# A change to a kernel

A Trainium2 kernel in raw Bass. Each change is traced through the code before it is run; then its result is given, and at the end why.

## The inputs

From the reference program:

~~~python
D_MODEL = 1024
BATCH = 1
SEQ = 256
DEPTH = 2
DEC_BATCH = 8
DEC_SEQ = 1
PAST_LEN = 2048
PAGE_SIZE = 128
SSD_HEADS = 16
SSD_HEAD_DIM = 64
SSD_INNER = SSD_HEADS * SSD_HEAD_DIM
SSD_GROUPS = 2
SSD_STATE = 128
SSD_CONV_DIM = SSD_INNER + 2 * SSD_GROUPS * SSD_STATE
CONV_WIDTH = 4
CHUNK = 128
LRU_HEADS = 16
LRU_BLOCK = 64
LRU_WIDTH = LRU_HEADS * LRU_BLOCK
LRU_C = 8.0
MIX_WIDTH = SSD_INNER + LRU_WIDTH
IN_WIDTH = SSD_INNER + SSD_CONV_DIM + SSD_HEADS + 2 * LRU_WIDTH
D_FF = 2816
N_EXPERTS = 8
TOP_K = 2
D_FF_EXPERT = 3584
N_DENSE = (DEPTH + 1) // 2
N_MOE = DEPTH // 2
EPS = 1e-6
kernel_name = "hymba_ssd_rglru_moe_step"
~~~

The reference program's inputs, by name, type and shape:

~~~text
x_prompt: float32 [1, 256, 1024]
x_sample: float32 [8, 1, 1024]
state_ssd: float32 [2, 8, 16, 64, 128]
state_ssd_conv: float32 [2, 8, 3, 1536]
state_lru: float32 [2, 8, 1024]
state_lru_conv: float32 [2, 8, 3, 1024]
ln_mix: float32 [2, 1024]
w_in: float32 [2, 1024, 4624]
ssd_conv_w: float32 [2, 4, 1536]
ssd_conv_b: float32 [2, 1536]
ssd_dt_bias: float32 [2, 16]
ssd_A_log: float32 [2, 16]
ssd_D: float32 [2, 16]
ssd_norm: float32 [2, 1024]
lru_conv_w: float32 [2, 4, 1024]
lru_conv_b: float32 [2, 1024]
lru_w_a: float32 [2, 16, 64, 64]
lru_b_a: float32 [2, 1024]
lru_w_x: float32 [2, 16, 64, 64]
lru_b_x: float32 [2, 1024]
lru_lambda: float32 [2, 1024]
lru_norm: float32 [2, 1024]
w_out: float32 [2, 2048, 1024]
ln_ffn: float32 [2, 1024]
ffn_w_gate: float32 [1, 1024, 2816]
ffn_w_up: float32 [1, 1024, 2816]
ffn_w_down: float32 [1, 2816, 1024]
moe_w_router: float32 [1, 1024, 8]
moe_w_gate: float32 [1, 8, 1024, 3584]
moe_w_up: float32 [1, 8, 1024, 3584]
moe_w_down: float32 [1, 8, 3584, 1024]
ln_final: float32 [1024]
~~~

## The kernel

This version passes the check below. Parts that the changes do not touch are left out, as marked.

~~~python
from contextlib import ExitStack
import concourse.bass as bass
from concourse import mybir
P = 128
F32 = mybir.dt.float32
F32R = mybir.dt.float32r
I32 = mybir.dt.int32
ALU = mybir.AluOpType
ACT = mybir.ActivationFunctionType
AX = mybir.AxisListType
LAYERS = 2
D = 1024
KD = D // P
TP, NB = 256, 8
T = TP + NB
Q = 128
NC = TP // Q
HEADS, HD, GROUPS, NS = 16, 64, 2, 128
CW = 4
XBC = 1536 // P
XT = 1024 // P
# ... lines 22 to 32 left out
SLOTS = P - NB
# ... lines 34 to 51 left out
    def add(self, bank, *name):
        assert name not in self.where, name
        self.where[name] = (bank, self.count[bank])
        self.count[bank] += 1
BA, BB, BN, Q0, Q1, Q2, Q3, Q4 = range(8)
SCAL_TILE = 4
XL_FIRST = 3
# ... lines 59 to 83 stand in the diff
        pl.add(Q0 + i, "par", i)
    for l in range(LAYERS):
        pl.add(BN, "ln_mix", l)
# ... lines 87 to 89 left out
        for m in range(XT):
            tile("xl", l, m)
            if m == SCAL_TILE:
                pl.add(Q0, "scal", l)
        for c in range(NC):
            for h in range(2):
# ... lines 96 to 101 stand in the diff
        for i in range(5):
# ... lines 103 to 130 stand in the diff
        for m in range(KD):
            tile("out", l, m)
        pl.add(BN, "ln_ffn", l)
# ... lines 134 to 191 left out
def trunk(nc, a, o):
    with ExitStack() as ctx:
        def sb(name, shape, dt=F32):
            return ctx.enter_context(nc.sbuf_tensor(name, shape, dt))
        def sem(name):
            return ctx.enter_context(nc.semaphore(name))
        bank = [ctx.enter_context(nc.psum_tensor(f"bank{i}", [P, 512], F32)) for i in range(8)]
        ident = sb("ident", [P, P])
        ones = sb("ones", [P, P])
        mean_d = sb("mean_d", [P, P])
        mean_g = sb("mean_g", [P, P])
        causal = sb("causal", [P, P])
        before = sb("before", [P, P])
# ... lines 205 to 211 stand in the diff
        dt_bias = sb("dt_bias", [HEADS, LAYERS])
        a_neg = sb("a_neg", [HEADS, LAYERS])
        d_skip = sb("d_skip", [HEADS, LAYERS])
        decay8 = sb("decay8", [P, LAYERS, XT])
        ndecay8 = sb("ndecay8", [P, LAYERS, XT])
# ... lines 217 to 221 left out
        dts = sb("dts", [HEADS, 6, T])
        DT, DTA, CUM, DEC, WDEC = 4, 5, 0, 1, 2
        sdt = sb("sdt", [HEADS, 2 * NB + 1])
        diag = sb("diag", [HEADS, HEADS])
        tok = sb("tok", [P, 7, HEADS])
# ... lines 227 to 234 stand in the diff
        arena = mixer_ctx.enter_context(nc.sbuf_tensor("arena", [P, 27200], F32))
        hn = mixer_ctx.enter_context(nc.sbuf_tensor("hn", [P, KD, T], F32))
        gate_w = mixer_ctx.enter_context(nc.sbuf_tensor("gate_w", [P, 2, XT, P], F32))
        xT = mixer_ctx.enter_context(nc.sbuf_tensor("xT", [P, KD, T], F32))
        at = [0]
        space = [arena]
        def carve(*shape):
            n = 1
            for s in shape:
                n *= s
            ap = space[0][:, at[0]:at[0] + n]
            at[0] += n
            names = "abcd"[:len(shape)]
            if len(shape) == 1:
                return ap
            return ap.rearrange(f"p ({' '.join(names)}) -> p {' '.join(names)}",
# ... lines 251 to 256 stand in the diff
        xlraw_at = at[0]
        xlraw = carve(XT, T + 3)
        at[0] = xlraw_at
        ig = carve(XT, T)
        at[0] = xlraw_at
        stf = carve(XT, NS)
        at[0] = xlraw_at + XT * (T + 3)
# ... lines 264 to 270 left out
        at[0] = ygl_at
# ... lines 272 to 276 left out
        at[0] = dtxe_at
# ... lines 278 to 280 left out
        at[0] = r_at
        crow = carve(XBC * P)
        at[0] = r_at + XT * T
        th_at = at[0]
        th = carve(XT, T)
        at[0] = th_at
# ... lines 287 to 295 stand in the diff
        at[0] = dtxe_at
# ... lines 297 to 319 left out
        at[0] = 0
# ... lines 321 to 353 left out
        consts_ready = sem("consts_ready")
        zeroed = sem("zeroed")
        par_landed = [sem(f"par_landed{l}") for l in range(LAYERS)]
# ... lines 357 to 361 left out
        st_landed = [sem(f"st_landed{i}") for i in range(2)]
        st_stored = [sem(f"st_stored{i}") for i in range(2)]
# ... lines 364 to 369 left out
        xc_ready = sem("xc_ready")
# ... lines 371 to 380 left out
        lru_exp = sem("lru_exp")
# ... lines 382 to 393 stand in the diff
        final_out = sem("final_out")
# ... lines 395 to 429 left out
        y_out = sem("y_out")
# ... lines 431 to 438 stand in the diff
                  for k in ("w_in", "w_out", "ffn_w_gate", "ffn_w_up", "ffn_w_down")}
# ... lines 440 to 462 left out
        def unit_used(eng, j):
            if j in HALVES:
                eng.wait_ge(half_used, HALVES.index(j) + 1)
            else:
                b, n = fill(*UNITS[SPLIT[j]][5])
                eng.wait_ge(full[b], n + 1)
        def landed(eng, j):
            u = SPLIT[j]
            s, n = slot_of_unit(u), UNITS[u][3] * UNITS[u][6]
            eng.wait_ge(w_landed[s], 16 * (sum(slot_of_unit(x) == s for x in range(u)) + 1))
            return wring[:, s, 0:n], fw[j % FSLOTS][0][:, 0:n], fw[j % FSLOTS][1][:, 0:n]
        def ffn_region_free(eng):
# ... lines 475 to 487 stand in the diff
            eng.dma_start(x_in[0:NB, 2, :], a["x_sample"].rearrange("b a d -> (b a) d")).then_inc(x_landed, 16)
        def load_parameters(eng, l):
            np_loads = 0
            def rows(view, tile, r0, n):
                nonlocal np_loads
                eng.dma_start(par_in[r0:r0 + n, tile, :], view).then_inc(par_landed[l], 16)
# ... lines 494 to 512 left out
        def _(sp):
            load_parameters(sp, 0)
            for i, (w, l, k0, kn, c, last, cols) in enumerate(UNITS):
                if i - RING in SPLIT:
                    sp.wait_ge(flo_ready, SPLIT.index(i - RING) + 1)
# ... lines 518 to 551 left out
        def _(pool):
            nc.gpsimd.memset(ident[:, :], 0.0).then_inc(pool_step, 1)
            nc.gpsimd.memset(mean_d[:, :], 1.0 / D).then_inc(consts_ready, 1)
            pool.wait_ge(pool_step, 1)
            nc.gpsimd.affine_select(out=ident[:, :], in_=ident[:, :], compare_op=ALU.not_equal, fill=1.0, base=0,
                                    pattern=[[-1, P]], channel_multiplier=1).then_inc(consts_ready, 1)
            nc.gpsimd.memset(eps[:, :], EPS).then_inc(consts_ready, 1)
            for dst, name in ((dt_bias, "ssd_dt_bias"), (a_neg, "ssd_A_log"), (d_skip, "ssd_D")):
                pool.dma_start(dst[:, :], a[name].rearrange("l h -> h l"), allow_slow_non_contiguous=True).then_inc(heads_landed, 16)
            nc.gpsimd.memset(ones[:, :], 1.0).then_inc(pool_step, 1)
            nc.gpsimd.memset(low_index[:, :, :], 1.0).then_inc(pool_step, 1)
            nc.gpsimd.memset(valid[:, :], 1.0).then_inc(pool_step, 1)
            nc.gpsimd.memset(gate_w[:, :, :, :], 0.0).then_inc(zeroed, 1)
            pool.wait_ge(pool_step, 4)
            for dst, src, op, fill_with, base, pattern, mult in (
                    (causal[:, :], ones[:, :], ALU.is_ge, 0.0, 0, [[1, P]], -1),
                    (before[:, :], ones[:, :], ALU.is_gt, 0.0, 0, [[1, P]], -1),
                    (low_index[:, :, :], low_index[:, :, :], ALU.is_gt, 0.0, 0, [[1, NE], [-1, NE]], 0),
                    (valid[:, 2:3], valid[:, 2:3], ALU.is_ge, 0.0, NB - P, [[0, 1]], 1)):
                nc.gpsimd.affine_select(out=dst, in_=src, compare_op=op, fill=fill_with, base=base,
                                        pattern=pattern, channel_multiplier=mult).then_inc(consts_ready, 1)
            nc.gpsimd.memset(mean_g[:, :], 1.0 / 512).then_inc(consts_ready, 1)
            pool.dma_start(w_router[:, :, :], a["moe_w_router"][0].rearrange("(k p) e -> p k e", p=P)
                           ).then_inc(heads_landed, 16)
# ... lines 576 to 584 stand in the diff
                    pool.wait_ge(full[b], n + 1)
# ... lines 586 to 598 left out
                for q in range(2):
# ... lines 600 to 605 stand in the diff
                pool.dma_start(conv_p[l, 0], crow[0:3, :]).then_inc(rows_out, 16)
# ... lines 607 to 609 left out
                for i in range(2):
                    b, n = fill("final", l, i)
# ... lines 612 to 641 stand in the diff
                pool.dma_start(lru_p[l], hrow[0:1, :]).then_inc(hrows_out, 16)
# ... lines 643 to 649 left out
            pool.wait_ge(hrows_out, LAYERS * 32)
# ... lines 651 to 654 left out
            for i, t in enumerate((2, 0, 1)):
# ... lines 656 to 658 left out
                else:
                    pool.dma_start(o[1].rearrange("b a d -> (b a) d"), outt[P - NB:P, 2, :]).then_inc(y_out, 16)
            pool.wait_ge(y_out, 48)
            pool.wait_ge(copies_out, 32)
            pool.wait_ge(rows_out, LAYERS * 64)
            pool.wait_ge(final_out, LAYERS * 16)
            pool.wait_ge(hrows_out, LAYERS * 32)
            for q in range(2):
                pool.wait_ge(st_stored[q], LAYERS * 64)
        @block.tensor
        def _(pe):
            def begin(*name):
                b, n = fill(*name)
                if n:
                    pe.wait_ge(evac[b], n)
                return bank[b]
            def done(ins, *name):
                ins.then_inc(full[fill(*name)[0]], 1)
            def evacuated(*name):
                b, n = fill(*name)
                pe.wait_ge(evac[b], n + 1)
            def mm(out, lhsT, rhs, start=True, stop=True):
                return nc.tensor.matmul(out, lhsT, rhs, start=start, stop=stop)
# ... lines 682 to 703 left out
            def split_product(out, j, k0, k_tiles, x_hi, x_lo, col0, hi_ready=None, lo_ready=None):
# ... lines 705 to 708 left out
                for kk in range(kn):
                    if hi_ready:
                        hi_ready(k0 + kk)
                    mm(out[:, 0:T], hi[:, kk], x_hi[:, row0 + kk], start=k0 + kk == 0, stop=False)
                    mm(out[:, 0:T], lo[:, kk], x_hi[:, row0 + kk], start=False, stop=False)
                for kk in range(kn):
                    if lo_ready:
# ... lines 716 to 727 stand in the diff
                    ready(i)
                    ins = mm(out[:, 0:T], weight, s, start=i == 0, stop=i == len(squares) - 1)
                done(ins, *name)
            pe.wait_ge(consts_ready, 3)
# ... lines 732 to 744 left out
            for m in range(KD):
# ... lines 746 to 749 left out
                done(ins, "x", m)
                if m >= SQUARES_BEHIND:
                    add_square(m - SQUARES_BEHIND)
            flip_parameters(0)
            for m in range(KD - SQUARES_BEHIND, KD):
                ins = add_square(m)
            done(ins, "ln_mix", 0)
            pe.wait_ge(consts_ready, 8)
            for l in range(LAYERS):
                if l:
                    mean_square(("ln_mix", l), mean_d[:, :], [sq[:, m] for m in range(KD)],
                                lambda i: pe.wait_ge(sq_ready, 16 * l + i + 1))
# ... lines 762 to 788 left out
                pe.wait_ge(xc_ready, 13 * l + 13)
# ... lines 790 to 800 left out
                done(ins, "btok", l)
                out = begin("cb", l)
                for c in range(NC):
                    for g in range(GROUPS):
                        i = 2 * c + g
# ... lines 806 to 811 stand in the diff
                        out = begin("state", l, c, g)
                        done(mm(out[:, :], btok[:, c, g, :], dtxe[:, c, 8 * g:8 * g + 8, :]), "state", l, c, g)
                for i in range(5):
                    out = begin("rows", l, i)
                    src = raw if i < 3 else xlraw
                    for q in range(4):
                        m = 4 * i + q if i < 3 else 4 * (i - 3) + q
                        ins = flip(out[0:11, q * P:(q + 1) * P], src[:, m, TP:TP + 11])
                    done(ins, "rows", l, i)
                for i in range(2):
                    out = begin("final", l, i)
                    evacuated("state", l, 1, i)
# ... lines 824 to 830 stand in the diff
                    done(mm(out[:, :], xc[:, XT + 2 + g, Q:2 * Q], ht0[:, 512 * g:512 * g + 512]), "inter", l, g)
                for m in range(XT):
                    project(("z", l, m), l, m, "z", lambda k: hn[:, k], KD)
                    out = begin("cum", l, m)
                    for i in range(2):
                        h = 2 * m + i
# ... lines 837 to 844 stand in the diff
                        for mt in range(XT):
                            for i, kind in enumerate(("ga", "gx")):
                                out = begin(kind, l, mt)
# ... lines 848 to 855 stand in the diff
                        for i in range(4):
                            out = begin("yT", l, i)
# ... lines 858 to 867 left out
                            done(ins, "yT", l, i)
                    if m == HROWS_AT:
                        pe.wait_ge(h_ready, l + 1)
                        for i in range(2):
                            out = begin("hrows", l, i)
# ... lines 873 to 878 stand in the diff
                    mean_square(("ssd_norm", l, g), mean_g[:, :], [xc[:, 4 * g + i] for i in range(4)],
# ... lines 880 to 1040 left out
        def _(act):
            def filled(*name):
                b, n = fill(*name)
                act.wait_ge(full[b], n + 1)
                return bank[b]
            def evacd(ins, *name):
                ins.then_inc(evac[fill(*name)[0]], 1)
            def evacuated(*name):
                b, n = fill(*name)
                act.wait_ge(evac[b], n + 1)
            def f(out, in_, fn=ACT.Copy, **kw):
                return nc.scalar.activation(out, in_, fn, **kw)
            def rms(name, i):
                out = filled(*name)
                evacd(f(rs[:, i, :], out[:, 0:T], ACT.Sqrt, bias=eps[:, :]), *name)
# ... lines 1056 to 1070 stand in the diff
                evacuated("x", m)
                f(sq[:, m], xT[:, m], ACT.Square).then_inc(sq_ready, 1)
            for l in range(LAYERS):
                rms(("ln_mix", l), 0)
                for m in range(XBC + 1):
                    if m < XBC:
                        evacd(f(raw[:, m, 3:], filled("xbc", l, m)[:, 0:T]), "xbc", l, m)
                    if m > 0:
                        act.wait_ge(conv_ready, 22 * l + m)
                        f(xc[:, m - 1, 0:TP], xc[:, m - 1, 0:TP], ACT.Silu).then_inc(xc_ready, 1)
# ... lines 1081 to 1089 left out
                f(xc[:, :, TP:T], xc[:, :, TP:T], ACT.Silu).then_inc(xc_ready, 1)
# ... lines 1091 to 1097 left out
                for c in range(NC):
                    f(dts[:, DEC, c * Q:(c + 1) * Q], dts[:, CUM, c * Q:(c + 1) * Q], ACT.Exp, scale=-1.0,
                      bias=dts[:, CUM, (c + 1) * Q - 1:(c + 1) * Q])
                f(sdt[:, 0:NB], dts[:, DTA, TP:T], ACT.Exp)
                f(dts[:, 3, 0:1], dts[:, CUM, TP - 1:TP], ACT.Exp).then_inc(dec_ready, 1)
                for m in range(XL_FIRST, XT):
                    evacd(f(xlraw[:, m, 3:], filled("xl", l, m)[:, 0:T]), "xl", l, m)
# ... lines 1105 to 1110 stand in the diff
                    out = filled("rows", l, i)
                    dst = crow[0:11, 512 * i:512 * i + 512] if i < 3 else lrow[0:11, 512 * (i - 3):512 * (i - 3) + 512]
                    evacd(f(dst, out[0:11, :]), "rows", l, i)
                for i in range(2):
                    evacd(f(stf[:, 4 * i:4 * i + 4, :].rearrange("p m n -> p (m n)"), filled("final", l, i)[:, :]),
                          "final", l, i)
                for m in range(XT + 1):
                    if m < XT:
                        evacd(f(ysz[:, m, :], filled("z", l, m)[:, 0:T]), "z", l, m)
# ... lines 1120 to 1127 stand in the diff
                        for mt in range(XT):
                            evacd(f(rg[:, mt, :], filled("ga", l, mt)[:, 0:T], ACT.Sigmoid, bias=col(l, PA, "b_a", mt)),
                                  "ga", l, mt)
                            evacd(f(ig[:, mt, :], filled("gx", l, mt)[:, 0:T], ACT.Sigmoid, bias=col(l, PA, "b_x", mt)),
# ... lines 1132 to 1134 left out
                    if 0 <= m - LRU_EXP_AT < XT // 2:
# ... lines 1136 to 1138 left out
                        for mt in pair:
                            f(rg[:, mt, :], rg[:, mt, :], ACT.Exp, scale=decay8[:, l, mt:mt + 1]).then_inc(lru_exp, 1)
                for i in range(2):
                    evacuated("z", l, XT - 1 - i)
# ... lines 1143 to 1150 stand in the diff
                    if m == HROWS_AT:
                        high_weights(OUT[l][0])
                        for i in range(2):
                            out = filled("hrows", l, i)
# ... lines 1155 to 1227 left out
            act.wait_ge(hrows_out, LAYERS * 32)
            for q in range(2):
                act.wait_ge(st_stored[q], LAYERS * 64)
            for p in range(SPLITS):
                split(0, p, first=True)
            act.wait_ge(hn_ready, 16 * LAYERS)
# ... lines 1234 to 1290 left out
        def _(dve):
            steps = [0]
            V = nc.vector
            def link(ins):
                steps[0] += 1
                ins.then_inc(dve_step, 1)
                dve.wait_ge(dve_step, steps[0])
            def filled(*name):
                b, n = fill(*name)
                dve.wait_ge(full[b], n + 1)
                return bank[b]
            def evacd(ins, *name):
                ins.then_inc(evac[fill(*name)[0]], 1)
            def evacuated(*name):
                b, n = fill(*name)
                dve.wait_ge(evac[b], n + 1)
            def stt(out, in0, scalar, in1, op0=ALU.mult, op1=ALU.add):
                return V.scalar_tensor_tensor(out=out, in0=in0, scalar=scalar, in1=in1, op0=op0, op1=op1)
            def tt(out, in0, in1, op):
                return V.tensor_tensor(out, in0, in1, op)
            def over(ap, *shape):
                return ap.unsqueeze(len(ap.shape)).broadcast_to(list(ap.shape) + list(shape))
# ... lines 1313 to 1319 left out
            def keep_parameters(l):
                for g in (2 * l, 2 * l + 1):
                    out = filled("par", g)
                    for q, i in enumerate(range(*PAR_TILES[g])):
                        r = par_rows(i)
                        c0 = sum(par_rows(x) for x in range(i % 7))
                        ins = V.tensor_copy(par[:, l, c0:c0 + r], out[:, q * P:q * P + r])
                    evacd(ins, "par", g)
                for g in (2 * l, 2 * l + 1):
# ... lines 1329 to 1334 stand in the diff
                link(V.reciprocal(rs[:, 0, :], rs[:, 0, :]))
                for k in range(KD):
                    stt(hn[:, k, :], xT[:, k, :], col(l, PA, gain, k), rs[:, 0, :], ALU.mult, ALU.mult
# ... lines 1338 to 1346 left out
            def conv_sample(l, src, dst, table, w, b, tiles, state):
                c0 = (0 if table is PA else PA_ROWS)
                cols = lambda name, i: par[:, l, c0 + table[name] + i:c0 + table[name] + i + tiles]
                t0, t1 = cs_t[:, 0, 0:tiles, :], cs_t[:, 1, 0:tiles, :]
                link(tt(t0, state(l, 0), over(cols(w, 0), NB), ALU.mult))
                for k in range(1, CW):
                    x = state(l, k) if k < CW - 1 else src[:, :, 3 + TP:3 + T]
# ... lines 1354 to 1379 stand in the diff
                link(V.memset(raw[:, :, 0:3], 0.0))
                for m in range(XBC):
                    evacuated("xbc", l, m)
                    conv(l, raw, xc, PA, "conv_w", "conv_b", XBC, m)
                    if l == 0 and m == PAR_LATE_AT:
                        keep_parameters(1)
                    if l == 0 and m == LAM_AT:
# ... lines 1387 to 1389 left out
                        stt(lam_t[:, 0], lam, -1.0, lam, ALU.mult, ALU.min).then_inc(lam_step, 1)
# ... lines 1391 to 1404 left out
                stt(dts[:, 1, :], dts[:, 0, :], -1.0, dts[:, 0, :], ALU.mult, ALU.min).then_inc(dt_arg, 1)
# ... lines 1406 to 1419 left out
                for m in range(XT):
# ... lines 1421 to 1425 left out
                    if m == SCAL_TILE + 1:
                        out = filled("scal", l)
                        V.tensor_copy(tok[:, :, :], out[:, 0:112].rearrange("p (i h) -> p i h", h=HEADS))
# ... lines 1429 to 1434 stand in the diff
                if l:
                    dve.wait_ge(hrows_out, 32 * l)
                for c in range(NC):
# ... lines 1438 to 1457 left out
                for m in range(XT + 1):
                    if m < XT:
# ... lines 1460 to 1465 left out
                        evacd(ins, "cum", l, m)
                    if m > 0:
                        dve.wait_ge(segexp_ready, 8 * l + m)
                        g = (m - 1) // 4
# ... lines 1470 to 1477 stand in the diff
                            n = (m1_ - m0) * T
# ... lines 1479 to 1481 left out
                            ins = stt(flat(th), tmp, 1.0, flat(th), ALU.add, ALU.mult)
                            if m1_ < XT:
                                link(ins)
# ... lines 1485 to 1491 stand in the diff
                for m in range(XT):
                    V.tensor_tensor_scan(th[:, m, 0:TP], rg[:, m, 0:TP], ig[:, m, 0:TP], 0.0, ALU.mult, ALU.add)
                h0 = par[:, l, PA_ROWS + PB["h0"]:PA_ROWS + PB["h0"] + 64].rearrange("p (b m) -> p m b", b=NB)
                link(tt(th[:, :, TP:T], rg[:, :, TP:T], h0, ALU.mult))
                tt(th[:, :, TP:T], th[:, :, TP:T], ig[:, :, TP:T], ALU.add).then_inc(h_ready, 1)
                for i in range(4):
                    out = filled("yT", l, i)
                    for q in range(2):
                        m = 2 * i + q
# ... lines 1501 to 1509 stand in the diff
                tt(ysz[:, :, 0:TP], ysz[:, :, 0:TP], xc[:, 0:XT, 0:TP], ALU.mult).then_inc(yssd_ready, 1)
                dve.wait_ge(h_ready, l + 1)
# ... lines 1512 to 1530 stand in the diff
                for m in range(XT):
                    stt(ygl[:, m, :], ygl[:, m, :], col(l, PA, "lru_norm", m), rs[:, 2, :], ALU.mult, ALU.mult
                        ).then_inc(mix_ready, 1)
                for g in range(GROUPS):
# ... lines 1535 to 1575 left out
            for q in range(2):
                dve.wait_ge(st_stored[q], LAYERS * 64)
# ... lines 1578 to 1592 left out
            tt(picked[:, :, :], picked[:, :, :], over(valid[:, :], NE), ALU.mult).then_inc(picks_ready, 1)
            link(V.reduce_max(m1[:, :], logit[:, :, :], AX.X))
            tt(ex[:, :, :], logit[:, :, :], over(m1[:, :], NE), ALU.subtract).then_inc(max_ready, 1)
            dve.wait_ge(xs_ready, 1)
            samples = xg_hi.rearrange("p i (q s) -> p (i q) s", s=P)[:, :, SLOTS:P]
# ... lines 1598 to 1614 left out
            V.tensor_scalar(passes[0:1, 0:1], most[0:1, 1:2], float(NE), None, ALU.add).then_inc(passes_ready, 1)
# ... lines 1616 to 1719 left out
            for i, t in enumerate((2, 0, 1)):
# ... lines 1721 to 1723 left out
                stt(outt[r, t, :], acc[r, t, :], ssum[r, t:t + 1], gfin[r, :], ALU.mult, ALU.mult).then_inc(y_ready, 1)
# ... lines 1725 to 1735 left out
    arrays, ins, outs = {}, {}, []
# ... lines 1737 to 1739 left out
        ins[name] = nc.dram_tensor(f"in_{name}", v.shape, mybir.dt.from_np(v.dtype), kind="ExternalInput").ap()
# ... lines 1741 to 1745 left out
~~~

## The check

Each version is built for the chip and then run in the instruction-level simulator with its race detector on. The run must end, and the outputs must be finite and agree with the reference within bounds. A version can fail by a data race, a semaphore race, a deadlock, NaN or inf, wrong values, a read of memory that it has not written, or a refusal by the build. The simulator fills memory that was never written with NaN and refuses most reads of bytes that still belong to an earlier tile.

## Change 1, to the kernel above

~~~diff
--- before.py
+++ after.py
@@ -59,25 +59,20 @@
 LRU_GATES_AT = 2
 LRU_EXP_AT = 3
 LRU_MULT_AT = 7
-SAM_AT_Z = {-1: 0, 1: 1, 3: 2, 5: 3, 7: 4}
-SAM_AT_GATE = {1: 5, 3: 6, 4: 7}
-DECAY_AT_Z = {0: 0, 2: 1, 4: 2, 6: 3, 8: 4}
-DECAY_AT_GATE = {2: 5, 4: 6, 5: 7}
-STATE_AT_Z = {1: 0, 3: 1, 5: 2, 7: 3}
+STEP_AT_Z = {1: 0, 3: 1, 5: 2, 7: 3}
+STATE_CHUNKS = 8
+ROWS_P = HD // STATE_CHUNKS
+CHUNK_N = ROWS_P * NS
+YSAM_AT = 6
 INTRA_AT = 1
 HROWS_AT = 5
 LRU_EARLY = 6
-BY_VECTOR = (5, 7)
 def plan_fills():
     pl = BankPlan()
     tiles = [0]
     def tile(*name):
         pl.add((BA, BB)[tiles[0] % 2], *name)
         tiles[0] += 1
-    samples = [0] * LAYERS
-    def sample(l):
-        pl.add((BN, Q0)[samples[l] % 2], "sam", l, samples[l])
-        samples[l] += 1
     for m in range(KD):
         tile("x", m)
     for i in range(4):
@@ -96,6 +91,7 @@
                 pl.add(Q1 + 2 * c + h, "xtok", l, c, h)
         pl.add(BN, "btok", l)
         pl.add(Q0, "cb", l)
+        pl.add(BN, "sin", l)
         for c in range(NC):
             for g in range(GROUPS):
                 pl.add(Q1 + 2 * c + g, "state", l, c, g)
@@ -103,28 +99,25 @@
             pl.add((Q1, Q2, Q3, Q4, BN)[i], "rows", l, i)
         for i in range(2):
             pl.add((BN, Q0)[i], "final", l, i)
-        sample(l)
         for g in range(GROUPS):
             tile("inter", l, g)
         for m in range(XT):
             tile("z", l, m)
             pl.add(Q1 + m % 4, "cum", l, m)
-            if m in SAM_AT_Z:
-                sample(l)
             if m == LRU_GATES_AT:
                 for mt in range(XT):
                     tile("ga", l, mt)
                     tile("gx", l, mt)
         for m in range(XT):
             tile("gate", l, m)
-            if m in SAM_AT_GATE:
-                sample(l)
             if m == INTRA_AT:
                 for i in range(4):
                     pl.add(Q1 + i, "yT", l, i)
             if m == HROWS_AT:
                 for i in range(2):
                     pl.add(Q2 + i, "hrows", l, i)
+            if m == YSAM_AT:
+                pl.add(Q0, "ysam", l)
         pl.add(Q1, "lru_norm", l)
         for g in range(GROUPS):
             pl.add((BN, Q0)[g], "ssd_norm", l, g)
@@ -205,7 +198,11 @@
         iota = sb("iota", [P, P])
         low_index = sb("low_index", [P, NE, NE])
         valid = sb("valid", [P, 3])
-        sam_bc = sb("sam_bc", [P, 2, 4 * P])
+        sam_tmp = sb("sam_tmp", [P, CHUNK_N])
+        sam_in = sb("sam_in", [P, HD + 2 * NS + 1])
+        sam_y = sb("sam_y", [P, HD])
+        pair_id = sb("pair_id", [P, HD])
+        half_of = sb("half_of", [P, 2])
         eps = sb("eps", [P, 1])
         w_router = sb("w_router", [P, KD, NE])
         par = sb("par", [P, LAYERS, PCOLS])
@@ -227,8 +224,6 @@
         ecum = sb("ecum", [P, HEADS])
         hexp = sb("hexp", [P, XT, 2 * NB + 1])
         sdx = sb("sdx", [P, XT, NB])
-        ypart = sb("ypart", [P, XT, NB, 8])
-        ysam = sb("ysam", [P, XT, NB])
         cs_t = sb("cs_t", [P, 2, XBC, NB])
         lam_t = sb("lam_t", [P, 4, LAYERS, XT])
         mixer_ctx = ExitStack()
@@ -251,6 +246,10 @@
                                 **{k: s for k, s in zip(names, shape)})
         raw_seg = at[0]
         raw = carve(XBC, T + 3)
+        sam_bc = carve(2, P)
+        sam_dx = carve(NB, HEADS)
+        sam_da = carve(NB, HEADS)[0:HEADS]
+        assert at[0] <= raw_seg + HEADS * NC * Q
         at[0] = raw_seg
         seg = carve(HEADS, NC, Q)
         xc = carve(XBC, T)
@@ -287,9 +286,9 @@
         lrow = carve(XT * P)
         at[0] = th_at + XT * T
         sq = th
-        states = carve(2, XT, NS)
+        states = carve(2, ROWS_P, NS)
         htf = carve(HEADS * HD)
-        prod = htf.rearrange("p (m n) -> p m n", n=NS)
+        prods = [t.rearrange("p (r n) -> p r n", n=NS) for t in (htf, sam_tmp[:, :])]
         assert at[0] <= 27200, at[0]
         at[0] = 0
         x_in = carve(3, D)
@@ -382,12 +381,13 @@
         mult_arg = sem("mult_arg")
         mult_ready = sem("mult_ready")
         h_ready = sem("h_ready")
-        sdecay_ready = sem("sdecay_ready")
         st_new = sem("st_new")
-        ysam_ready = sem("ysam_ready")
         half_done = sem("half_done")
         prod_ready = sem("prod_ready")
-        vprod_ready = sem("vprod_ready")
+        tmp_ready = sem("tmp_ready")
+        sum_ready = sem("sum_ready")
+        sin_ready = sem("sin_ready")
+        sbc_ready = sem("sbc_ready")
         ysq_ready = sem("ysq_ready")
         lsq_ready = sem("lsq_ready")
         mix_ready = sem("mix_ready")
@@ -431,8 +431,8 @@
         passes_ready = sem("passes_ready")
         def par_rows(i):
             return (PA_ROWS, PB_ROWS, 96, 96, 96, 96, 96)[i % 7]
-        def st_view(t, l, b):
-            return t[l, b].rearrange("(m h) p n -> (h p) m n", h=2)
+        def st_view(t, l, q):
+            return t[l].rearrange("b h p n -> (b h) p n")[:, ROWS_P * q:ROWS_P * q + ROWS_P, :]
         def fill(*name):
             return PLAN.where[name]
         w_view = {k: a[k].rearrange("l (k p) n -> l p k n", p=P)
@@ -475,13 +475,6 @@
             for q in range(2):
                 eng.wait_ge(st_stored[q], 64)
             eng.wait_ge(hrows_out, 32)
-        def c_read(eng, l, b):
-            if b in BY_VECTOR:
-                eng.wait_ge(vprod_ready, len(BY_VECTOR) * l + BY_VECTOR.index(b) + 1)
-            else:
-                eng.wait_ge(prod_ready, by_pool(l, b))
-        def by_pool(l, b):
-            return (NB - len(BY_VECTOR)) * l + sum(x not in BY_VECTOR for x in range(b + 1))
         def load_tokens(eng):
             eng.dma_start(x_in[:, 0:2, :], a["x_prompt"].rearrange("a (t p) d -> p (a t) d", p=P)
                            ).then_inc(x_landed, 16)
@@ -576,9 +569,30 @@
             ssd_p, conv_p, lru_p, lconv_p, ssd_s, conv_s, lru_s, lconv_s = o[2:]
             pool.dma_start(conv_s[:, :, 0:2, :], a["state_ssd_conv"][:, :, 1:3, :]).then_inc(copies_out, 16)
             pool.dma_start(lconv_s[:, :, 0:2, :], a["state_lru_conv"][:, :, 1:3, :]).then_inc(copies_out, 16)
-            def load_states(l, b):
-                pool.dma_start(states[:, b % 2, :, :], st_view(a["state_ssd"], l, b)
-                               ).then_inc(st_landed[b % 2], 16)
+            def load_states(l, q):
+                pool.dma_start(states[:, q % 2, :, :], st_view(a["state_ssd"], l, q)
+                               ).then_inc(st_landed[q % 2], 16)
+            sam_b, sam_c = (sam_in[:, HD + i * NS:HD + (i + 1) * NS].unsqueeze(1).broadcast_to([P, ROWS_P, NS])
+                            for i in range(2))
+            def state_term(l, q):
+                n = STATE_CHUNKS * l + q
+                if n >= 2:
+                    pool.wait_ge(sum_ready, n - 1)
+                pool.wait_ge(st_landed[q % 2], 16 * (n // 2 + 1))
+                dx = sam_in[:, ROWS_P * q:ROWS_P * q + ROWS_P].unsqueeze(2).broadcast_to([P, ROWS_P, NS])
+                nc.gpsimd.tensor_tensor(prods[q % 2], dx, sam_b, ALU.mult).then_inc(tmp_ready, 1)
+            def state_out(l, q):
+                n = STATE_CHUNKS * l + q
+                pool.wait_ge(st_new, n + 1)
+                pool.dma_start(st_view(ssd_s, l, q), states[:, q % 2, :, :]).then_inc(st_stored[q % 2], 16)
+                prod = prods[q % 2]
+                nc.gpsimd.tensor_tensor(prod, states[:, q % 2, :, :], sam_c, ALU.mult).then_inc(prod_ready, 1)
+                pool.wait_ge(prod_ready, n + 1)
+                nc.gpsimd.tensor_tensor(prod[:, :, 0:NS // 2], prod[:, :, 0:NS // 2], prod[:, :, NS // 2:NS], ALU.add
+                                        ).then_inc(half_done, 1)
+                if q + 2 < STATE_CHUNKS:
+                    pool.wait_ge(st_stored[q % 2], 16 * (n // 2 + 1))
+                    load_states(l, q + 2)
             for l in range(LAYERS):
                 if l:
                     b, n = fill("gx", l - 1, XT - 1)
@@ -600,6 +614,12 @@
                     if l:
                         pool.wait_ge(st_stored[q], 64 * l)
                     load_states(l, q)
+                pool.wait_ge(xc_ready, 13 * l + 13)
+                for i in range(2):
+                    spread = sam_bc[:, i, :].rearrange("p (b g j) -> p b g j", b=NB, g=GROUPS)
+                    tiles = xc[:, XT + 2 * i:XT + 2 * i + 2, TP:T].rearrange("p g b -> p b g")
+                    nc.gpsimd.tensor_copy(spread, tiles.unsqueeze(3).broadcast_to([P, NB, GROUPS, HEADS // GROUPS])
+                                          ).then_inc(sbc_ready, 1)
                 for i in range(5):
                     b, n = fill("rows", l, i)
                     pool.wait_ge(evac[b], n + 1)
@@ -612,30 +632,11 @@
                     pool.wait_ge(evac[b], n + 1)
                 pool.dma_start(ssd_p[l, 0].rearrange("(m b) p n -> (b p) m n", b=2), stf[:, :, :]
                                ).then_inc(final_out, 16)
-                halves = 18 * l
-                for b in range(NB):
-                    st = states[:, b % 2]
-                    pool.wait_ge(st_new, 8 * l + b + 1)
-                    pool.dma_start(st_view(ssd_s, l, b), st).then_inc(st_stored[b % 2], 16)
-                    if b not in BY_VECTOR:
-                        c_all = sam_bc[:, b % 2, 2 * P:].rearrange("p (g n) -> p g n", g=GROUPS)
-                        nc.gpsimd.tensor_tensor(
-                            prod.rearrange("p (g m) n -> p g m n", g=GROUPS), st.rearrange("p (g m) n -> p g m n", g=GROUPS),
-                            c_all.unsqueeze(2).broadcast_to([P, GROUPS, 4, NS]), ALU.mult).then_inc(prod_ready, 1)
-                        c_read(pool, l, b)
-                        for w in (64, 32, 16):
-                            nc.gpsimd.tensor_tensor(prod[:, :, 0:w], prod[:, :, 0:w], prod[:, :, w:2 * w], ALU.add
-                                                    ).then_inc(half_done, 1)
-                            halves += 1
-                            pool.wait_ge(half_done, halves)
-                        nc.gpsimd.tensor_tensor(ypart[:, :, b, :], prod[:, :, 0:8], prod[:, :, 8:16], ALU.add
-                                                ).then_inc(ysam_ready, 1)
-                        pool.wait_ge(ysam_ready, by_pool(l, b))
-                    else:
-                        c_read(pool, l, b)
-                    if b + 2 < NB:
-                        pool.wait_ge(st_stored[b % 2], 64 * l + 16 * (b // 2 + 1))
-                        load_states(l, b + 2)
+                for q in range(STATE_CHUNKS):
+                    state_term(l, q)
+                    if q:
+                        state_out(l, q - 1)
+                state_out(l, STATE_CHUNKS - 1)
                 for i in range(2):
                     b, n = fill("hrows", l, i)
                     pool.wait_ge(evac[b], n + 1)
@@ -716,12 +717,6 @@
                         lo_ready(k0 + kk)
                     ins = mm(out[:, 0:T], hi[:, kk], x_lo[:, row0 + kk], start=False, stop=k0 + kk == k_tiles - 1)
                 return ins
-            def spread_sample(l, b):
-                out = begin("sam", l, b)
-                for i in range(4):
-                    ins = mm(out[:, i * P:(i + 1) * P], xc[:, XT + i, TP + b:TP + b + 1].to_broadcast([P, P]),
-                             ident[:, :])
-                done(ins, "sam", l, b)
             def mean_square(name, weight, squares, ready):
                 out = begin(*name)
                 for i, s in enumerate(squares):
@@ -806,6 +801,13 @@
                         ins = mm(out[:, i * P:(i + 1) * P], xc[:, XT + g, c * Q:(c + 1) * Q],
                                  xc[:, XT + 2 + g, c * Q:(c + 1) * Q])
                 done(ins, "cb", l)
+                out = begin("sin", l)
+                pe.wait_ge(sin_ready, l + 1)
+                mm(out[:, 0:HD], sam_dx[:, :, :], pair_id[:, :])
+                pe.wait_ge(sbc_ready, 2 * l + 2)
+                for i in range(2):
+                    mm(out[:, HD + i * NS:HD + (i + 1) * NS], sam_bc[:, i, :], ident[:, :])
+                done(mm(out[:, HD + 2 * NS:HD + 2 * NS + 1], sam_da[:, :, :], ones[0:HEADS, 0:1]), "sin", l)
                 evacuated("btok", l)
                 for c in range(NC):
                     for g in range(GROUPS):
@@ -824,7 +826,6 @@
                     for q in range(4):
                         ins = flip(out[:, q * P:(q + 1) * P], htf[:, (4 * i + q) * P:(4 * i + q + 1) * P])
                     done(ins, "final", l, i)
-                spread_sample(l, 0)
                 for g in range(GROUPS):
                     out = begin("inter", l, g)
                     evacuated("state", l, 0, g)
@@ -837,8 +838,6 @@
                         ins = mm(out[:, i * TP:(i + 1) * TP], ident[0:HEADS, h:h + 1].to_broadcast([HEADS, P]),
                                  dts[:, CUM, 0:TP])
                     done(ins, "cum", l, m)
-                    if m in SAM_AT_Z:
-                        spread_sample(l, SAM_AT_Z[m])
                     if m == LRU_GATES_AT:
                         pe.wait_ge(conv_ready, 22 * l + 22)
                         pe.wait_ge(gatew_landed, 64 * (l + 1))
@@ -848,8 +847,6 @@
                                 done(mm(out[:, 0:T], gate_w[:, i, mt, :], xlc[:, mt, :]), kind, l, mt)
                 for m in range(XT):
                     project(("gate", l, m), l, m, "gate", lambda k: hn[:, k], KD)
-                    if m in SAM_AT_GATE:
-                        spread_sample(l, SAM_AT_GATE[m])
                     if m == INTRA_AT:
                         for g in range(GROUPS):
                             evacuated("inter", l, g)
@@ -873,6 +870,13 @@
                             for q in range(4):
                                 ins = flip(out[0:9, q * P:(q + 1) * P], th[:, 4 * i + q, TP - 1:T])
                             done(ins, "hrows", l, i)
+                    if m == YSAM_AT:
+                        out = begin("ysam", l)
+                        pe.wait_ge(sum_ready, STATE_CHUNKS * (l + 1))
+                        heads = ident[:, :].rearrange("p (b m i) -> p i m b", b=NB, i=2)
+                        for i in range(2):
+                            ins = mm(out[i * HD:(i + 1) * HD, 0:XT * NB], sam_y[:, :], heads[:, i])
+                        done(ins, "ysam", l)
                 mean_square(("lru_norm", l), mean_d[:, :], [rg[:, m] for m in range(XT)],
                             lambda i: pe.wait_ge(lsq_ready, 2 * l + 1 + (i >= LRU_EARLY)))
                 for g in range(GROUPS):
@@ -1056,15 +1060,6 @@
             def high_weights(j):
                 w, hi, _ = landed(act, j)
                 f(hi, w).then_inc(fhi_ready, 1)
-            def start_sample(l, b):
-                if 8 * l + b >= 2:
-                    c_read(act, l, b - 2) if b >= 2 else c_read(act, l - 1, b + 6)
-                evacd(f(sam_bc[:, b % 2, :], filled("sam", l, b)[:, :]), "sam", l, b)
-                act.wait_ge(st_landed[b % 2], 16 * (4 * l + b // 2 + 1))
-                for mt in range(XT):
-                    v = states[:, b % 2, mt, :]
-                    ins = f(v, v, scale=hexp[:, mt, b:b + 1])
-                ins.then_inc(sdecay_ready, 1)
             load_tokens(act)
             act.wait_ge(consts_ready, 3)
             for m in range(KD):
@@ -1105,6 +1100,7 @@
                 evacuated("scal", l)
                 f(ecum[:, :], tok[:, 4, :], ACT.Exp).then_inc(ecum_ready, 1)
                 evacd(f(btok.rearrange("p c g n -> p (c g n)"), filled("btok", l)[:, :]), "btok", l)
+                evacd(f(sam_in[:, :], filled("sin", l)[:, 0:HD + 2 * NS + 1]), "sin", l)
                 for g in range(GROUPS):
                     evacd(f(ht0[:, 512 * g:512 * g + 512], filled("state", l, 0, g)[:, :]), "state", l, 0, g)
                 for i in range(5):
@@ -1120,8 +1116,6 @@
                     if m > 0:
                         evacuated("cum", l, m - 1)
                         f(seg[:, 2 * m - 2:2 * m], seg[:, 2 * m - 2:2 * m], ACT.Exp).then_inc(segexp_ready, 1)
-                    if m in DECAY_AT_Z:
-                        start_sample(l, DECAY_AT_Z[m])
                     if m == LRU_GATES_AT:
                         act.wait_ge(rows_out, 64 * (l + 1))
                         act.wait_ge(final_out, 16 * (l + 1))
@@ -1143,8 +1137,6 @@
                 f(ysz[:, :, :], ysz[:, :, :], ACT.Silu).then_inc(z_ready, 1)
                 for m in range(XT):
                     evacd(f(ygl[:, m, :], filled("gate", l, m)[:, 0:T], ACT.Gelu_apprx_tanh), "gate", l, m)
-                    if m in DECAY_AT_GATE:
-                        start_sample(l, DECAY_AT_GATE[m])
                     if m == INTRA_AT:
                         act.wait_ge(mult_arg, l + 1)
                         f(th[:, :, :], th[:, :, :], ACT.Sqrt).then_inc(mult_ready, 1)
@@ -1329,6 +1321,10 @@
                     evacuated("par", g)
             keep_parameters(0)
             dve.wait_ge(consts_ready, 8)
+            tt(pair_id[:, :], ident[:, 0:HD], ident[:, HD:P], ALU.add)
+            for i in range(2):
+                for p0 in range(2):
+                    V.memset(half_of[HD * p0:HD * p0 + HD, i:i + 1], float(p0 == i))
             link(V.tensor_tensor_scan(iota[:, :], ones[:, :], ones[:, :], -1.0, ALU.mult, ALU.add))
             def normed(name, l, gain):
                 evacuated(*name)
@@ -1354,26 +1350,23 @@
                     link(tt(t1, x, over(cols(w, k * tiles), NB), ALU.mult))
                     link(tt(t0, t0, t1, ALU.add))
                 tt(dst[:, :, TP:T], t0, over(cols(b, 0), NB), ALU.add).then_inc(conv_ready, 1)
-            def state(l, b):
-                dve.wait_ge(sdecay_ready, 8 * l + b + 1)
-                st = states[:, b % 2]
-                for m in range(XT):
-                    g = m // 4
-                    ins = stt(st[:, m, :], sam_bc[:, b % 2, g * P:(g + 1) * P], sdx[:, m, b:b + 1], st[:, m, :])
-                ins.then_inc(st_new, 1)
+            def advance(l, q):
+                dve.wait_ge(tmp_ready, STATE_CHUNKS * l + q + 1)
+                st = states[:, q % 2, :, :]
+                stt(st, st, sam_in[:, HD + 2 * NS:HD + 2 * NS + 1], prods[q % 2]).then_inc(st_new, 1)
+            def sum_state(l, q):
+                dve.wait_ge(half_done, STATE_CHUNKS * l + q + 1)
+                V.reduce_sum(sam_y[:, ROWS_P * q:ROWS_P * q + ROWS_P], prods[q % 2][:, :, 0:NS // 2], AX.X
+                             ).then_inc(sum_ready, 1)
+            def step_state(l, q):
+                if q >= 2:
+                    sum_state(l, q - 2)
+                if q < STATE_CHUNKS:
+                    advance(l, q)
             def low_weights(j):
                 dve.wait_ge(fhi_ready, j + 1)
                 w, hi, lo = landed(dve, j)
                 tt(lo, w, hi.bitcast(F32), ALU.subtract).then_inc(flo_ready, 1)
-            def read_state(l, b):
-                dve.wait_ge(st_new, 8 * l + b + 1)
-                scratch = ig.rearrange("p m t -> p (m t)")[:, 0:XT * NS]
-                c_all = sam_bc[:, b % 2, 2 * P:].rearrange("p (g n) -> p g n", g=GROUPS)
-                tt(scratch.rearrange("p (g m n) -> p g m n", g=GROUPS, n=NS),
-                   states[:, b % 2].rearrange("p (g m) n -> p g m n", g=GROUPS),
-                   c_all.unsqueeze(2).broadcast_to([P, GROUPS, 4, NS]), ALU.mult).then_inc(vprod_ready, 1)
-                c_read(dve, l, b)
-                link(V.reduce_sum(ysam[:, :, b:b + 1], scratch.rearrange("p (m n) -> p m n", n=NS), AX.X))
             for l in range(LAYERS):
                 normed(("ln_mix", l), l, "ln_mix")
                 filled("xbc", l, 0)
@@ -1429,6 +1422,11 @@
                         evacd(V.tensor_copy(hexp[:, :, :], out[:, 112:248].rearrange("p (m i) -> p m i", m=XT)), "scal", l)
                         evacuated("scal", l)
                         link(tt(sdx[:, :, :], xc[:, 0:XT, TP:T], hexp[:, :, NB:2 * NB], ALU.mult))
+                        tt(sam_dx.rearrange("p b (m i) -> p b m i", i=2), over(sdx.rearrange("p m b -> p b m"), 2),
+                           half_of[:, :].unsqueeze(1).unsqueeze(1).broadcast_to([P, NB, XT, 2]), ALU.mult)
+                        tt(sam_da[:, :, :], over(sdt[:, 0:NB], HEADS),
+                           ident[0:HEADS, 0:HEADS].unsqueeze(1).broadcast_to([HEADS, NB, HEADS]), ALU.mult
+                           ).then_inc(sin_ready, 1)
                     evacuated("xl", l, m)
                     conv(l, xlraw, xlc, PB, "lconv_w", "lconv_b", XT, m)
                 conv_sample(l, xlraw, xlc, PB, "lconv_w", "lconv_b", XT, lru_state_cols)
@@ -1470,8 +1468,8 @@
                         v = seg[:, 2 * m - 2:2 * m]
                         tt(v, v, cbm[:, :, g, :].unsqueeze(1).broadcast_to([P, 2, NC, Q]), ALU.mult
                            ).then_inc(seg_done, 1)
-                    if m in STATE_AT_Z:
-                        state(l, STATE_AT_Z[m])
+                    if m in STEP_AT_Z:
+                        step_state(l, STEP_AT_Z[m])
                     if m == LRU_MULT_AT:
                         dve.wait_ge(lru_exp, XT * (l + 1))
                         for m0, m1_ in ((0, 3), (3, 6), (6, 8)):
@@ -1485,7 +1483,7 @@
                         ins.then_inc(mult_arg, 1)
                 dve.wait_ge(mult_arg, l + 1)
                 link(tt(ig[:, :, :], ig[:, :, :], xlc[:, :, :], ALU.mult))
-                state(l, 4)
+                step_state(l, 4)
                 dve.wait_ge(mult_ready, l + 1)
                 link(V.memset(th[:, :, 0:1], 1.0))
                 link(tt(ig[:, :, :], ig[:, :, :], th[:, :, :], ALU.mult))
@@ -1501,9 +1499,7 @@
                         ins = stt(xc[:, m, 0:TP], xc[:, m, 0:TP], hexp[:, m, 2 * NB:2 * NB + 1],
                                   out[:, q * TP:(q + 1) * TP])
                     evacd(ins, "yT", l, i)
-                state(l, 5)
-                read_state(l, 5)
-                state(l, 6)
+                step_state(l, 5)
                 for i in range(4):
                     evacuated("yT", l, i)
                 dve.wait_ge(z_ready, l + 1)
@@ -1512,19 +1508,18 @@
                 for i in range(2):
                     evacuated("gate", l, LRU_EARLY - 1 - i)
                 tt(ygl[:, 0:LRU_EARLY, :], ygl[:, 0:LRU_EARLY, :], th[:, 0:LRU_EARLY, :], ALU.mult).then_inc(ylru_ready, 1)
+                step_state(l, 6)
                 low_weights(OUT[l][0])
-                state(l, 7)
-                read_state(l, 7)
+                for q in range(7, STATE_CHUNKS + 2):
+                    step_state(l, q)
                 for i in range(2):
                     evacuated("gate", l, XT - 1 - i)
                 tt(ygl[:, LRU_EARLY:, :], ygl[:, LRU_EARLY:, :], th[:, LRU_EARLY:, :], ALU.mult).then_inc(ylru_ready, 1)
                 link(tt(xc[:, 0:XT, TP:T], xc[:, 0:XT, TP:T],
                         hexp[:, :, 2 * NB:2 * NB + 1].broadcast_to([P, XT, NB]), ALU.mult))
-                dve.wait_ge(ysam_ready, 6 * (l + 1))
-                for b0, b1 in ((0, 5), (6, 7)):
-                    ins = V.reduce_sum(ysam[:, :, b0:b1], ypart[:, :, b0:b1, :], AX.X)
-                link(ins)
-                link(tt(xc[:, 0:XT, TP:T], xc[:, 0:XT, TP:T], ysam[:, :, :], ALU.add))
+                out = filled("ysam", l)[:, 0:XT * NB].rearrange("p (m b) -> p m b", b=NB)
+                evacd(tt(xc[:, 0:XT, TP:T], xc[:, 0:XT, TP:T], out, ALU.add), "ysam", l)
+                evacuated("ysam", l)
                 tt(ysz[:, :, TP:T], ysz[:, :, TP:T], xc[:, 0:XT, TP:T], ALU.mult).then_inc(yssd_ready, 1)
                 evacuated("lru_norm", l)
                 link(V.reciprocal(rs[:, 2, :], rs[:, 2, :]))
~~~

### Trace

1. Hunks in order.
   - Constants and plan: eight p-row chunks replace eight samples. "sam" fills go; "sin" goes in BN after "cb", "ysam" in Q0 at gate 6.
   - Buffers: `sam_tmp`, `sam_in`, `sam_y`, `pair_id`, `half_of` added; `ypart`, `ysam` removed. `sam_bc`, `sam_dx`, `sam_da` are carved behind `raw`, inside `seg`. `prods` is `htf` and `sam_tmp`.
   - Semaphores: `tmp_ready`, `sum_ready`, `sin_ready`, `sbc_ready` added. `st_view` makes (b h) the partition.
   - Pool: `sbc_ready` copies, `state_term`, `state_out`. PE: "sin" and "ysam" matmuls. ACT: per-sample decay removed, "sin" evacuated. DVE: `sam_dx`, `sam_da`, `advance`, `sum_state`, "ysam" added from PSUM.

2. Space. The named buffers add 1024+321+64+64+2 = 1475 floats and remove 1024+512+64 = 1600. `states` stays 2·8·128 = 2048. The carve ends at 3204+256+128+128 = 3716, below the asserted 4096.

3. Does `seg` overwrite the new carves too early? The three new carves lie in `seg` tiles m=6 and 7 (3072 to 4096). The `seg` work follows `filled("cum", l, m)`, and PE issues "cum" after "sin". The Trainium skill says matmuls complete in program order, so the "sin" reads are over. At the next layer, Pool waits `xc_ready` 13·l+13, after `raw` has already replaced `seg`. Layer 1's parameter transfer happens in the xbc convolution loop, before `xc_ready` reaches 13, so parameter input is not live there either.

4. "sin" values. `sam_dx[p,b,2m+i] = sdx[p,m,b]*half_of[p,i]`, and `pair_id[p,j]` is 1 where p%64 = j. The product puts head 2m+i, row j on output partition 16b+h. `sam_bc` holds B, C as n by (b,g,j); a matmul against `ident` gives (b h) by n with h = 8g+j, agreeing with the old g = m//4. `sam_da.T @ ones` selects `sdt[h,b]`. Columns are 64+256+1 = 321, within one bank. All four are complete products on disjoint columns, so repeated starts clear no pending accumulation.

5. Who writes those inputs first? `half_of` and `pair_id` precede the linked `iota` scan on DVE. `sdx` is linked before `sam_dx`; `sin_ready` rides the later `sam_da` on the same queue and PE waits for l+1. `sam_bc` gets two increments per layer and PE waits 2l+2: 2, then 4. `ones` precedes the `consts_ready` 8 that PE awaits. `sdt` reaches DVE through `dec_ready`, which ACT raises on the instruction right after the `Exp` that writes `sdt`; the detailed waits are left out.

6. Can "sin" deadlock? PE waits for Pool, which waits for ACT's 13th `xc_ready`, issued before ACT's `btok` evacuation. `begin("sin")` needs "btok" evacuated, which needs only "scal" evacuated by DVE at xl tile 5. `sin_ready` follows there. Pool's wait comes before rows, whose evacuation is later. No cycle appears.

7. Chunk pipeline, first trips. Pool: term 0 (`tmp_ready` 1), term 1 (2), out 0 waits `st_new` 1. DVE step 0 and step 1 advance. Out 0 stores, multiplies by C, waits `prod_ready` 1, halves (`half_done` 1), waits `st_stored[0]` 16 and loads chunk 2. Term 2 waits `sum_ready` 1; DVE step 2 gives it after `half_done` 1, then waits `tmp_ready` 3. The order matches.

8. Last trips. Term 7 waits `sum_ready` 6, given by sum 5 in step 7; step 7 then waits `tmp_ready` 8. Out 6 had `st_new` 7, out 7 gets `st_new` 8. Steps 8 and 9 take `half_done` 7 and 8. Layer 1 begins with n=8 waiting `sum_ready` 7 and `st_landed[0]` 80: four loads before plus the fifth. Final stores count 128 per parity, as waited.

9. Do `prods` or `states` collide? Term q writes `prods[q%2]` after sum q-2. Pool overwrites it with the C product only after `st_new`, when DVE has read it. The skill warns that consecutive Pool instructions are no barrier between cores; the product and halving have a wait between them, and stay on the same partitions. The reload waits the store, and Pool's product read was confirmed by `prod_ready`. `htf` as `prods[0]` is first written after Pool has waited for both "final" evacuations, hence after PE's flips. The same wait also covers `sam_in`, evacuated earlier on ACT.

10. Shapes and engines. Pool touches only SBUF. `stt` runs in place on [P,8,128] with a [P,1] scalar. The reduce takes [P,8,64] to [P,8]. `st_view` merges contiguous b and h and takes 8 rows of 128, full 128 partitions. `sdx.rearrange` is called on a tensor rather than a slice; no printed line forbids it.

11. "ysam": `heads[:, i]` picks column 16b+2m+i in (m b) order, so partitions 64i to 64i+63 get y for head 2m+i, matching `xc`. The output starts at partitions 0 and 64, legal column positions. DVE reads one PSUM operand. Q0's preceding fill is "final" 1, evacuated by ACT; "ssd_norm" 1 waits DVE's evacuation.

12. Could PE's new `sum_ready` 8(l+1) wait after gate 6 block DVE? Step 6 follows gates 4 and 5 evacuated. Steps 7 to 9 come before the wait for gate 7. Between them `low_weights(OUT[l][0])` needs ACT's `high_weights` at gate 5 and the OUT unit in the ring. The ring depth and units are left out; with two or more slots, the unit two before OUT is done by gate 6 even at one tile per unit. No cycle can be shown.

13. Does later FFN storage overwrite `htf` before sum 6? `ffn_region_free` waits `st_stored` and `hrows_out` only, neither after sum 6. The users of that helper are left out. Sum 6 precedes PE's "ysam" and hence the output projection, so work depending on the mixer's result is ordered.

14. Forecast: a pass. The riskiest new access is `sam_bc` inside `seg`, closed by PE order between "sin" and "cum"; the riskiest wait is `sum_ready` at gate 6, closed by DVE's steps preceding its gate 7 wait. Residual risk lies in the unseen ring and the unseen overlay users.

Verdict before the run: it passes the check (chance of passing: 80 in 100).

### Result

The version passed the check.

## Why change 1 passed

A near version failed with a data race:

~~~text
RaceCondition: Serialization hazard (Pool instruction with Q7 core 4 writing SBUF partitions 64-79 then Pool instruction with Q7 core 0 writing SBUF partitions 64-79): the earlier instruction is Pool instruction #9 and engine Pool is only synchronized with Pool instructions through #5 when the current instruction issues; two Q7 cores both reading, or both writing, the same 16 SBUF partitions at the same time can corrupt data and hang the Pool engine (seen on trn2 hardware). Make the Pool engine wait for the earlier instruction's completion before it issues the current one.
Earlier instruction:
[cut]
~~~

From that version to this one:

~~~diff
--- before.py
+++ after.py
@@ -552,7 +552,4 @@
             for dst, name in ((dt_bias, "ssd_dt_bias"), (a_neg, "ssd_A_log"), (d_skip, "ssd_D")):
                 pool.dma_start(dst[:, :], a[name].rearrange("l h -> h l"), allow_slow_non_contiguous=True).then_inc(heads_landed, 16)
-            for i in range(2):
-                nc.gpsimd.memset(half_of[64 * i:64 * i + 64, i:i + 1], 1.0).then_inc(consts_ready, 1)
-                nc.gpsimd.memset(half_of[64 * i:64 * i + 64, 1 - i:2 - i], 0.0).then_inc(consts_ready, 1)
             nc.gpsimd.memset(ones[:, :], 1.0).then_inc(pool_step, 1)
             nc.gpsimd.memset(low_index[:, :, :], 1.0).then_inc(pool_step, 1)
@@ -753,5 +750,5 @@
                 ins = add_square(m)
             done(ins, "ln_mix", 0)
-            pe.wait_ge(consts_ready, 12)
+            pe.wait_ge(consts_ready, 8)
             for l in range(LAYERS):
                 if l:
@@ -1324,6 +1321,9 @@
                     evacuated("par", g)
             keep_parameters(0)
-            dve.wait_ge(consts_ready, 12)
+            dve.wait_ge(consts_ready, 8)
             tt(pair_id[:, :], ident[:, 0:HD], ident[:, HD:P], ALU.add)
+            for i in range(2):
+                for p0 in range(2):
+                    V.memset(half_of[HD * p0:HD * p0 + HD, i:i + 1], float(p0 == i))
             link(V.tensor_tensor_scan(iota[:, :], ones[:, :], ones[:, :], -1.0, ALU.mult, ALU.add))
             def normed(name, l, gain):
~~~

The easiest place to break was the `half_of` setup, whose columns need different values on partitions 0-63 and 64-127. In the near version Pool did it with `nc.gpsimd.memset(half_of[64 * i:64 * i + 64, i:i + 1], 1.0)` and its zero twin. With i = 1 the operand of the first starts at partition 64, so core 0 writes 64-79. A Pool memset over 128 partitions, such as that of `eps`, has core 4 on those partitions. No Pool wait stands between them in the printed lines. The message names core 4, then core 0, on 64-79, the earlier one being #9 with Pool synchronized only through #5; the later one is an i = 1 `half_of` memset, since the repair takes only the `half_of` memsets off Pool and those with i = 1 are the ones that put core 0 on 64-79, and the earlier one is likely the `eps` memset.

The deciding rule, two cores both reading, or both writing, the same 16 partitions without a completion wait, comes from the message. The GPSIMD page adds that consecutive Pool instructions are no barrier between cores.

Here `V.memset(half_of[HD * p0:HD * p0 + HD, i:i + 1], float(p0 == i))` puts the writes on Vector, ahead of the linked scan and of `sam_dx`. `consts_ready` is back to 8, matching its increments: three, four selects, `mean_g`. The new Pool compute operands (`xc`, `sam_bc`, `prods`, `states`, `sam_in`) all start at partition 0 and keep one core map.

On a chip. No chip run of this version is shown, and a pass in the simulator leaves that open.

The trace in hindsight. The forecast was right. Steps 7 to 9 decided it for the new pipeline: the counts 1, 6, 8, 80 and 128 recount correctly, and step 9's "stay on the same partitions" also answers the Q7 hazard there. Step 5 placed the `half_of` writes on Vector but did not see why that engine matters.

Step 6 is false in "which needs only "scal" evacuated by DVE": before the `btok` evacuation ACT also evacuates five "xl" tiles (3 to 7) and needs the "btok" fill; these waits close no cycle in the printed lines.

Steps 12 and 13 rested on left-out ring and FFN lines, and step 10 on a guess about `sdx.rearrange`; for the simulator and build the pass settles these.

To carry over. When a change adds Pool compute instructions on a partition slice that does not start at 0, count the Q7 cores from the operand's start and look for a completion wait after earlier Pool instructions that touch the same 16 partitions with another core.
